# Two-layer transformer: banded attention, spatial gating, squared-ReLU feed-forward, split-precision products

A Trainium2 kernel in raw Bass, and a series of changes to it. Each change is traced through the code, then its result is given.

The kernel runs `DEPTH` layers over 512 tokens and 1024 features, each a mixing block of chunked banded attention and spatial gating followed by a feed-forward block in four quarters, and ends with a final norm. Weights stream through four slots: the sync engine loads `raw`, the scalar engine or GpSimd makes the rounded part `whi`, GpSimd makes the remainder `wlo`, and the tensor engine sums three products per chunk. PSUM banks 0 to 3 rotate over the projections, while banks 4 to 7 serve scores, transposes, gating and attended values, and some of the norm statistics. The vector engine evicts the projections and computes many of the elementwise steps, sharing buffers such as `sq` and `pp` with the scalar engine and reusing `kt` and `vt` in the gating. Each engine runs its own program, and only counted semaphores order them, with thresholds computed from the layer, quarter and position.

## The inputs

The reference program's inputs, by name, type and shape:

~~~text
x: float32 [1, 512, 1024]
norm_mix: float32 [2, 1024]
w_in: float32 [2, 1024, 1792]
sinks: float32 [2, 8]
w_s: float32 [2, 8, 128, 128]
b_s: float32 [2, 8, 128]
w_o: float32 [2, 1024, 1024]
norm_ffn: float32 [2, 1024]
w_up: float32 [2, 1024, 4096]
w_down: float32 [2, 4096, 1024]
norm_final: float32 [1024]
~~~

## The kernel

This version passes the check below. Parts that the changes do not touch are left out, as marked.

~~~python
from contextlib import ExitStack
import concourse.bass as bass
from concourse import mybir
F32 = mybir.dt.float32
F32R = mybir.dt.float32r
ALU = mybir.AluOpType
ACT = mybir.ActivationFunctionType
AX = mybir.AxisListType
P = 128
DEPTH = 2
SEQ = 512
D = 1024
KC = D // P
CHUNK = 64
NCH = SEQ // CHUNK
HD = 64
HQ = 8
NTOK = SEQ // P
GROUPS = 8
FF = 4 * D
QUARTERS = FF // D
EPS = 1e-6
GELU_C = 0.7978845608028654
GELU_A = 0.044715
LOWEST = -3.4028234663852886e38
GV_POS, K_POS, Q_POS, V_POS, U_POS, WO_POS, MLP_POS = 0, 4, 5, 9, 10, 14, 22
PER_QUARTER = 2 * KC
PER_LAYER = MLP_POS + QUARTERS * PER_QUARTER
SLOTS = 4
BANKS = 4
CREDIT = 4
OUT_BY_DVE = 5
WARM = 4
BY_POOL = 3
def slot_of(pos):
    return (pos - MLP_POS) % SLOTS
SLOT_USES = [sum(slot_of(i) == s for i in range(PER_LAYER)) for s in range(SLOTS)]
def landed_value(layer, pos):
    s = slot_of(pos)
    before = sum(slot_of(i) == s for i in range(pos))
    return (layer * SLOT_USES[s] + before + 1) * 16
def mlp_landed_value(layer, quad, s):
    before = sum(slot_of(i) == s for i in range(MLP_POS))
    return (layer * SLOT_USES[s] + before + quad + 1) * 16
def before_in_slot(pos):
    s = slot_of(pos)
    back = [i for i in range(pos) if slot_of(i) == s]
    return back[-1] if back else max(i for i in range(PER_LAYER) if slot_of(i) == s) - PER_LAYER
FM_PER_LAYER = PER_LAYER - K_POS
def fm_of(pos):
    return pos - K_POS
def bank_of(fm):
    return (fm + 2) % BANKS
def before_in_bank(fm):
    if fm >= BANKS:
        return fm - BANKS
    return max(j for j in range(FM_PER_LAYER) if bank_of(j) == bank_of(fm)) - FM_PER_LAYER
C_ORDER = (0, 2, 1, 3)
def build(nc, x, gains, weights, sinks, ws, bs, alibi, ident_in, out):
    with ExitStack() as ctx:
        def sb(name, shape, dt=F32):
            return ctx.enter_context(nc.sbuf_tensor(name, shape, dt))
        def sem(name):
            return ctx.enter_context(nc.semaphore(name))
# ... lines 65 to 107 left out
        bank = [ctx.enter_context(nc.psum_tensor(f"bank{i}", [P, 512], F32)) for i in range(8)]
# ... lines 109 to 173 left out
        out_stored = sem("out_stored")
        def sgu_bank(pr):
            return 4 + (pr + 2) % 4
        def mixbuf(pr):
            return (vt if pr % 2 else kt)[:, CHUNK:]
        def group_value(layer, pos):
            return layer * PER_LAYER + (pos + 1 + CREDIT)
        def evicted_value(layer, fm):
            return layer * FM_PER_LAYER + (fm + 1 + CREDIT)
        def final(m):
            return band[:, m // 2, (m % 2) * 4:(m % 2) * 4 + 4, :].rearrange("p n k -> p (n k)")
        block = ctx.enter_context(nc.Block())
        @block.sync
        def _(sp):
            def load(layer, pos, group):
                sp.wait_ge(wlo_ready, group_value(layer, before_in_slot(pos)))
                sp.dma_start(raw[:, slot_of(pos), :], weights[bass.ds(group, 1)].rearrange("a p f -> (a p) f")) \
                    .then_inc(raw_landed[slot_of(pos)], 16)
            with sp.Fori(0, DEPTH) as l:
                for pos in range(MLP_POS):
                    load(l, pos, l * PER_LAYER + pos)
                    if pos == 3:
                        lo, hi = slice(0, CHUNK), slice(CHUNK, P)
                        wl = ws[bass.ds(l, 1)].rearrange("a j g i -> (a j) g i")
                        sp.dma_start(wst[lo, :, :], wl[lo, :, :]).then_inc(gate_landed, 16)
                        sp.dma_start(wst[hi, :, CHUNK:P], wl[hi, :, CHUNK:P]).then_inc(gate_landed, 16)
                        for r in range(2):
                            src = bs[bass.ds(l, 1), r].rearrange("a c i -> a (c i)").broadcast_to([HD, 4 * P])
                            sp.dma_start(bsb[r * HD:(r + 1) * HD, :, :].rearrange("p c i -> p (c i)"), src) \
                                .then_inc(gate_landed, 16)
                with sp.Fori(0, QUARTERS * PER_QUARTER // SLOTS) as quad:
                    for s in range(SLOTS):
                        sp.wait_ge(wlo_ready, l * PER_LAYER + quad * SLOTS + (MLP_POS + s - SLOTS + 1 + CREDIT))
                        group = l * PER_LAYER + quad * SLOTS + (MLP_POS + s)
                        sp.dma_start(raw[:, s, :], weights[bass.ds(group, 1)].rearrange("a p f -> (a p) f")) \
                            .then_inc(raw_landed[s], 16)
            for m in range(OUT_BY_DVE):
                sp.wait_ge(out_ready, m + 1)
                sp.dma_start(out[m], final(m)).then_inc(out_stored, 16)
            sp.wait_ge(out_stored, 16 * KC)
        @block.gpsimd
        def _(pool):
            pool.memset(zero[:, :], 0.0).then_inc(zero_set, 1)
            pool.memset(eps[:, 0:1], EPS)
            pool.memset(eps[:, 1:2], 4 * EPS).then_inc(wlo_ready, CREDIT)
            for m in range(2, KC, 2):
                pool.dma_start(xt[:, m:m + 2, :], x[m:m + 2].rearrange("m p t -> p m t")).then_inc(x_landed[m // 2], 16)
            pool.wait_ge(zero_set, 1)
            def low(slot, cols, ready):
                pool.tensor_tensor(wlo[:, slot, cols], raw[:, slot, cols], whi[:, slot, cols], ALU.subtract) \
                    .then_inc(ready, 1)
            with pool.Fori(0, DEPTH) as l:
                for pos in range(MLP_POS):
                    s = slot_of(pos)
                    if pos < BY_POOL:
                        pool.wait_ge(raw_landed[s], landed_value(l, pos))
                        pool.wait_ge(group_done, group_value(l, before_in_slot(pos)))
                        parts = 2 if pos == 0 else 1
                        for h in range(parts):
                            cols = slice(h * (D // parts), (h + 1) * (D // parts))
                            pool.tensor_tensor(whi[:, s, cols], raw[:, s, cols],
                                               zero[:, :].broadcast_to([P, D // parts]), ALU.add) \
                                .then_inc(whi_by_pool, 1)
                            pool.wait_ge(whi_by_pool, l * (BY_POOL + 1) + (pos + 1 + (h if pos == 0 else 1)))
                            if h < parts - 1:
                                low(s, cols, half_ready)
                        low(s, cols, wlo_ready)
                    else:
                        pool.wait_ge(whi_ready, l * (PER_LAYER - BY_POOL) + (pos - BY_POOL + 1))
                        low(s, slice(0, D), wlo_ready)
                with pool.Fori(0, QUARTERS * PER_QUARTER // SLOTS) as quad:
                    for s in range(SLOTS):
                        pool.wait_ge(whi_ready, l * (PER_LAYER - BY_POOL) + quad * SLOTS + (MLP_POS + s - BY_POOL + 1))
                        low(s, slice(0, D), wlo_ready)
            pool.wait_ge(rbc_ready, 2 * DEPTH + 1)
            for m in range(OUT_BY_DVE, KC):
                pool.wait_ge(scaled_ready, m - OUT_BY_DVE + 1)
                pool.tensor_tensor(final(m), gv[:, m - OUT_BY_DVE, :], rbc[:, :], ALU.mult).then_inc(out_by_pool, 1)
        @block.tensor
        def _(pe):
            def products(pos, lay, q, hi, lo, before_chunk=None, order=range(KC)):
                s = slot_of(pos)
                o = bank[bank_of(fm_of(pos))][:, :]
                pe.wait_ge(wlo_ready, lay * PER_LAYER + q * PER_QUARTER + (pos + 1 + CREDIT))
                for kc in order:
                    if before_chunk:
                        before_chunk(kc)
                    wc = slice(kc * P, (kc + 1) * P)
                    pe.matmul(o, wlo[:, s, wc], hi[:, kc, :], start=(kc == order[0]), stop=False)
                    pe.matmul(o, whi[:, s, wc], hi[:, kc, :], start=False, stop=False)
                    mm = pe.matmul(o, whi[:, s, wc], lo[:, kc, :], start=False, stop=(kc == order[-1]))
                mm.then_inc(group_done, 1)
            def statistics(norm, columns):
                pe.wait_ge(sumsq_steps, norm * (KC - 1) + (KC - 1))
                for t in range(NTOK):
                    mm = pe.matmul(columns[:, t:t + 1], sumsq[:, t * P:(t + 1) * P], ones[:, 0:1],
                                   start=True, stop=True)
                mm.then_inc(stat_filled, 1)
            def spread(norm, row):
                for t in range(NTOK):
                    pe.wait_ge(diag_ready, norm * NTOK + (t + 1))
                    mm = pe.matmul(row[:, t * P:(t + 1) * P], ones[:, :], diag[:, t, :], start=True, stop=True)
                mm.then_inc(r_filled, 1)
            def bank_free(lay, fm):
                pe.wait_ge(evicted, evicted_value(lay, before_in_bank(fm)))
            pe.wait_ge(ones_set, 2)
            pe.wait_ge(diag_zeroed, 1)
            for i in range(WARM):
                pe.matmul(bank[7][:, :], ones[:, :], diag[:, :, :].rearrange("p t k -> p (t k)"),
                          start=True, stop=True)
            with pe.Fori(0, DEPTH) as l:
                for s4 in range(4):
                    pos = GV_POS + s4
                    s = slot_of(pos)
                    steps = [(t, b) for b in range(2) for t in range(NTOK)]
                    if s4 == 3:
                        steps.sort()
                    for t, b in steps:
# ... lines 292 to 297 left out
                        if t == 0:
                            pe.wait_ge(xlo_ready, l * (2 * KC) + (kc + 1))
                        o = bank[4 + t][:, :]
                        pe.matmul(o, xhi[:, kc, tok], wlo[:, s, wc], start=(kc == 0), stop=False)
                        pe.matmul(o, xhi[:, kc, tok], whi[:, s, wc], start=False, stop=False)
                        mm = pe.matmul(o, xlo[:, kc, tok], whi[:, s, wc], start=False, stop=(kc == KC - 1))
                        if s4 == 3 and b == 1 and t < NTOK - 1:
                            mm.then_inc(gv_done, 1)
                    mm.then_inc(group_done, 1)
                bank_free(l, 3)
                statistics(2 * l, bank[1])
                def project(pos, before_chunk=None):
                    fm = fm_of(pos)
                    if fm in (2, 3):
                        pe.wait_ge(rbc_ready, 2 * l + 1)
                    else:
                        bank_free(l, fm)
                    products(pos, l, 0, xhi, xlo, before_chunk)
                def scores(ci):
                    c = C_ORDER[ci]
                    half, tp = c // 2, c % 2
                    part = slice(half * HD, (half + 1) * HD)
                    pe.wait_ge(evicted, evicted_value(l, fm_of(Q_POS) + 2 * tp + 1))
                    for nh in range(2):
                        f = 2 * ci + nh
                        if f < 4:
                            pe.wait_ge(square_ready, l * 8 + (f + 1))
                        else:
                            pe.wait_ge(scores_taken, l * 8 + (f - 4 + 1))
                        for n in range(4 * nh, 4 * nh + 4):
                            mm = pe.matmul(bank[4 + f % 4][:, (n % 4) * P:(n % 4 + 1) * P],
                                           qt[part, n, 2 * tp:2 * tp + 2, :].rearrange("p t q -> p (t q)"),
                                           kt[part, n * CHUNK:n * CHUNK + P], start=True, stop=True)
                        mm.then_inc(scores_filled, 1)
                def turn_probs(ci):
                    c = C_ORDER[ci]
                    pe.wait_ge(probs_ready, l * 4 + (ci + 1))
                    for nh in range(2):
                        f = 2 * ci + nh
                        if ci == 0:
                            pe.wait_ge(scores_taken, l * 8 + (6 + nh + 1))
                        elif ci == 1:
                            pe.wait_ge(vband_taken, l * 2 + (nh + 1))
                        else:
                            pe.wait_ge(sgu_taken, l * 4 + (f - 4 + 1))
                        for n in range(4 * nh, 4 * nh + 4):
                            mm = pe.transpose(bank[4 + (f + 2) % 4][:, (n % 4) * P:(n % 4 + 1) * P],
                                              band[:, c, n, :], ident[:, :])
                        mm.then_inc(pt_filled, 1)
# ... lines 347 to 369 left out
                project(U_POS + 2)
                def mix_positions(pr):
                    pe.wait_ge(pt_taken, l * 8 + (pr + 1))
                    for t in range(NTOK):
                        for r in range(2):
                            g = 2 * pr + r
                            mm = pe.matmul(bank[sgu_bank(pr)][r * HD:(r + 1) * HD, t * P:(t + 1) * P],
                                           gv[:, t, g * HD:(g + 1) * HD], wst[:, g, :], start=True, stop=True)
                    mm.then_inc(sgu_filled, 1)
                pe.wait_ge(gate_landed, l * 64 + 64)
                pe.wait_ge(zeros_set, 1)
                pe.wait_ge(vn_ready, l * 4 + 4)
                for pr in range(4):
                    mix_positions(pr)
                def turn_others(kc):
                    if kc == 2:
                        turn_probs(2)
                    if kc == 5:
                        turn_probs(3)
                project(U_POS + 3, turn_others)
                pe.wait_ge(pt_taken, l * 8 + 8)
                for b in range(4):
                    for n in range(2 * b, 2 * b + 2):
                        for half in range(2):
                            part = slice(half * HD, (half + 1) * HD)
                            mm = pe.matmul(bank[4 + b][part, (n % 2) * 256:(n % 2 + 1) * 256],
                                           vband[:, n, part], band[:, 2 * half:2 * half + 2, n, :],
                                           start=True, stop=True)
                    mm.then_inc(pv_filled, 1)
                def mixed(kc):
                    if kc == 0:
                        pe.wait_ge(att_lo, l * 4 + 4)
                    if kc >= 4:
                        pe.wait_ge(sgu_lo, l * 4 + (kc - 4 + 1))
                for m in range(KC):
                    pos = WO_POS + m
                    bank_free(l, fm_of(pos))
                    products(pos, l, 0, ahi, alo, mixed if m == 0 else None, order=(4, 5, 6, 0, 1, 2, 3, 7))
                def mlp_group(q, pos, hi, lo, before_chunk=None):
                    pe.wait_ge(evicted, l * FM_PER_LAYER + q * PER_QUARTER + (fm_of(pos) - BANKS + 1 + CREDIT))
                    products(pos, l, q, hi, lo, before_chunk)
                def rest_of_quarter(q):
                    for m in range(1, KC):
                        mlp_group(q, MLP_POS + m, xhi, xlo)
                    for m in range(KC):
                        mlp_group(q, MLP_POS + KC + m, ahi, alo,
                                  (lambda kc: pe.wait_ge(hid_lo, l * (QUARTERS * KC) + q * KC + (kc + 1)))
                                  if m == 0 else None)
                def first_up(kc):
                    pe.wait_ge(xlo_ready, l * (2 * KC) + (KC + kc + 1))
                    if kc == KC - 1:
                        statistics(2 * l + 1, bank[4])
                mlp_group(0, MLP_POS, xhi, xlo, first_up)
                spread(2 * l + 1, bank[5])
                with pe.Fori(0, QUARTERS - 1) as q:
                    rest_of_quarter(q)
                    mlp_group(q, MLP_POS + PER_QUARTER, xhi, xlo)
                rest_of_quarter(QUARTERS - 1)
            statistics(2 * DEPTH, bank[4])
            spread(2 * DEPTH, bank[5])
        @block.scalar
        def _(act):
            def high(l, pos, q=0):
                s = slot_of(pos)
                if pos < MLP_POS:
                    act.wait_ge(raw_landed[s], landed_value(l, pos))
                    act.wait_ge(group_done, group_value(l, before_in_slot(pos)))
                else:
                    k = pos - MLP_POS
                    act.wait_ge(raw_landed[s], l * (16 * SLOT_USES[s]) + q * (16 * PER_QUARTER // SLOTS)
                                + mlp_landed_value(0, k // SLOTS, s))
                    act.wait_ge(group_done, l * PER_LAYER + q * PER_QUARTER
                                + (pos - SLOTS + 1 + CREDIT))
                act.activation(whi[:, s, :], raw[:, s, :], ACT.Copy).then_inc(whi_ready, 1)
            def norm_chunk(norm, m, gain_col):
                act.mul(xhi[:, m, :], xt[:, m, :], gain_col).then_inc(xhi_ready, 1)
                dst = sumsq[:, :] if m == 0 else sq[:, m % 2, :]
                if m >= 3:
                    act.wait_ge(sumsq_steps, norm * (KC - 1) + (m - 2))
                act.activation(dst, xt[:, m, :], ACT.Square).then_inc(sq_ready, 1)
            def std(norm, columns):
                act.activation(root[:, :], eps[:, 0:1], ACT.Sqrt)
                act.wait_ge(stat_filled, norm + 1)
                act.activation(rcol[:, :], columns[:, 0:NTOK], ACT.Sqrt, scale=1.0 / D, bias=eps[:, 0:1]) \
                    .then_inc(std_ready, 1)
            def take_spread(norm, row):
                act.wait_ge(r_filled, norm + 1)
                act.copy(rbc[:, :], row[:, :]).then_inc(rbc_ready, 1)
            act.dma_start(gain[:, :], gains).then_inc(gain_landed, 16)
            act.dma_start(xt[:, 0:2, :], x[0:2].rearrange("m p t -> p m t")).then_inc(x_landed[0], 16)
            act.wait_ge(wlo_ready, CREDIT)
            act.activation(root[:, :], eps[:, 0:1], ACT.Square)
            act.wait_ge(gain_landed, 16)
            for m in range(KC):
                act.wait_ge(x_landed[m // 2], 16)
                norm_chunk(0, m, gain[:, m:m + 1])
            act.dma_start(ident[:, :], ident_in).then_inc(const_landed, 16)
            act.dma_start(bias[:, :, :, :].rearrange("p c a k -> p (c a k)"), alibi).then_inc(const_landed, 16)
            for r in range(2):
                src = sinks[:, r].rearrange("(a l) c -> a (l c)", a=1).broadcast_to([HD, DEPTH * 4])
                act.dma_start(sink[r * HD:(r + 1) * HD, :], src).then_inc(const_landed, 16)
            with act.Fori(0, DEPTH) as l:
                def softmax(ci):
                    c = C_ORDER[ci]
                    act.wait_ge(negmax_ready, l * 4 + (ci + 1))
                    for n in range(NCH):
                        act.activation(band[:, c, n, :], band[:, c, n, :], ACT.Exp, bias=negmax[:, c, n:n + 1],
                                       accum_out=den[:, c, n:n + 1])
                    act.wait_ge(sinkarg_ready, l * 4 + (ci + 1))
                    act.activation(sinkexp[:, c, :], sinkarg[:, c, :], ACT.Exp).then_inc(exps_done, 1)
                def square_gate(t):
# ... lines 481 to 487 left out
                    act.activation(pp[:, t % 2, :], bank[4 + t][:, :], ACT.Square, scale=rcol[:, t:t + 1]) \
                        .then_inc(square_ready, 1)
                def tanh(k):
                    act.wait_ge(poly_ready, l * 8 + (k + 1))
                    act.activation(pp[:, k % 2, :], pp[:, k % 2, :], ACT.Tanh, scale=GELU_C * GELU_A) \
                        .then_inc(tanh_ready, 1)
                def centred_square(t):
                    act.wait_ge(centred, l * 4 + (t + 1))
                    if t >= 2:
                        act.wait_ge(gvar_ready, l * 4 + (t - 1))
                    act.activation(sq[:, t % 2, :], gv[:, t, :], ACT.Square).then_inc(csq_ready, 1)
                def take_turned(ci):
                    c = C_ORDER[ci]
                    for f in range(2 * ci, 2 * ci + 2):
                        act.wait_ge(pt_filled, l * 8 + (f + 1))
                        act.copy(band[:, c, 4 * (f % 2):4 * (f % 2) + 4, :],
                                 bank[4 + (f + 2) % 4][:, :].rearrange("p (n k) -> p n k", n=4)).then_inc(pt_taken, 1)
                def product_high(pr):
                    act.wait_ge(sgu_ready, l * 4 + (pr + 1))
                    act.copy(ahi[:, 4 + pr, :], sq[:, pr % 2, :]).then_inc(sgu_hi, 1)
                def gelu_square(c):
                    act.wait_ge(evicted, evicted_value(l, fm_of(U_POS) + c))
                    act.wait_ge(gelu_ready, l * 8 + (c + 3))
                    act.activation(pp[:, c % 2, :], z[:, c % 2, :], ACT.Square).then_inc(square_ready, 1)
                def gelu_u(c):
                    gelu_square(c)
                    tanh(4 + c)
# ... lines 515 to 551 left out
                high(l, 15)
                gelu_u(1)
                take_turned(0)
                take_turned(1)
                high(l, 16)
                gelu_u(2)
                product_high(0)
                product_high(1)
                take_turned(2)
                product_high(2)
                take_turned(3)
                def attended_high(b):
                    act.wait_ge(pv_filled, l * 4 + (b + 1))
                    act.copy(ahi[:, 0:4, b * P:(b + 1) * P].rearrange("p t (n q) -> p t n q", n=2),
                             bank[4 + b][:, :].rearrange("p (n t q) -> p t n q", n=2, t=4)).then_inc(att_hi, 1)
                gelu_square(3)
                attended_high(0)
                tanh(7)
                attended_high(1)
                attended_high(2)
                attended_high(3)
                product_high(3)
                high(l, 17)
                for m in range(KC):
                    act.wait_ge(evicted, evicted_value(l, fm_of(WO_POS + m)))
                    norm_chunk(2 * l + 1, m, gain[:, bass.ds(l * (2 * KC) + (KC + m), 1)])
                    high(l, WO_POS + m + 4)
                def hidden_high(q, m):
                    act.wait_ge(hid_ready, l * (QUARTERS * KC) + q * KC + (m + 1))
                    act.copy(ahi[:, m % KC, :], pp[:, m % 2, :]).then_inc(hid_hi, 1)
                    high(l, MLP_POS + m + 4, q)
                def rest_of_quarter(q, last):
                    for m in range(1, KC):
                        hidden_high(q, m)
                    for m in range(KC):
                        if last:
                            act.wait_ge(evicted, l * FM_PER_LAYER + q * PER_QUARTER
                                        + (fm_of(MLP_POS + KC + m) + 1 + CREDIT))
                            norm_chunk(2 * l + 2, m, gain[:, bass.ds(l * (2 * KC) + (2 * KC + m), 1)])
                        if not last or m < KC - 4:
                            high(l, MLP_POS + KC + m + 4, q)
                def next_first(q):
                    act.wait_ge(hid_ready, l * (QUARTERS * KC) + q * KC + (KC + 1))
                    act.copy(ahi[:, 0, :], pp[:, 0, :]).then_inc(hid_hi, 1)
                    high(l, MLP_POS + PER_QUARTER + 4, q)
                std(2 * l + 1, bank[4])
                take_spread(2 * l + 1, bank[5])
                hidden_high(0, 0)
                with act.Fori(0, QUARTERS - 1) as q:
                    rest_of_quarter(q, False)
                    next_first(q)
                rest_of_quarter(QUARTERS - 1, True)
            for m in range(OUT_BY_DVE, KC):
                g = gain[:, 2 * DEPTH * KC + m:2 * DEPTH * KC + m + 1]
                act.mul(gv[:, m - OUT_BY_DVE, :], xt[:, m, :], g).then_inc(scaled_ready, 1)
            std(2 * DEPTH, bank[4])
            take_spread(2 * DEPTH, bank[5])
            for m in range(OUT_BY_DVE, KC):
                act.wait_ge(out_by_pool, m - OUT_BY_DVE + 1)
                act.dma_start(out[m], final(m)).then_inc(out_stored, 16)
        @block.vector
        def _(dve):
            def norm_low(norm, m, gain_col):
                dve.wait_ge(xhi_ready, norm * KC + (m + 1))
                dve.scalar_tensor_tensor(xlo[:, m, :], xt[:, m, :], gain_col, xhi[:, m, :],
                                         ALU.mult, ALU.subtract).then_inc(xlo_ready, 1)
            def add_square(norm, m):
                if m >= 1:
                    dve.wait_ge(sq_ready, norm * KC + (m + 1))
                    if m >= 2:
                        dve.wait_ge(sumsq_steps, norm * (KC - 1) + (m - 1))
                    dve.tensor_tensor(sumsq[:, :], sumsq[:, :], sq[:, m % 2, :], ALU.add).then_inc(sumsq_steps, 1)
            def rms(norm):
                dve.wait_ge(std_ready, norm + 1)
                dve.reciprocal(rcol[:, :], rcol[:, :]).then_inc(rcol_ready, 1)
                dve.wait_ge(rcol_ready, norm + 1)
                for t in range(NTOK):
                    dve.tensor_scalar(diag[:, t, :], ident[:, :], rcol[:, t:t + 1], None, ALU.mult) \
                        .then_inc(diag_ready, 1)
            dve.memset(wst[P // 2:P, :, 0:P // 2], 0.0).then_inc(zeros_set, 1)
            dve.memset(diag[:, :, :], 0.0).then_inc(diag_zeroed, 1)
            dve.memset(ones[:, :], 1.0).then_inc(ones_set, 1)
            dve.memset(kt[:, 0:CHUNK], 0.0).then_inc(ones_set, 1)
            dve.memset(vt[:, 0:CHUNK], 0.0).then_inc(group_done, CREDIT)
            dve.memset(sinkarg[:, :, :], 0.0).then_inc(evicted, CREDIT)
            dve.wait_ge(gain_landed, 16)
            for m in range(KC):
                dve.wait_ge(x_landed[m // 2], 16)
# ... lines 640 to 642 left out
            with dve.Fori(0, DEPTH) as l:
                def scaled(pos, dst):
                    by_chunk = lambda ap: ap.rearrange("p (n q) -> p n q", n=NCH)
                    dve.wait_ge(group_done, group_value(l, pos))
                    dve.tensor_tensor(dst, by_chunk(bank[bank_of(fm_of(pos))][:, :]), by_chunk(rbc[:, :]),
                                      ALU.mult).then_inc(evicted, 1)
                def scores(ci):
                    c = C_ORDER[ci]
                    for f in range(2 * ci, 2 * ci + 2):
                        dve.wait_ge(scores_filled, l * 8 + (f + 1))
                        src = bank[4 + f % 4]
                        first = 1 if f % 2 == 0 else 0
                        if first:
                            dve.scalar_tensor_tensor(band[:, c, 0, :], src[:, 0:P], HD ** -0.5, bias[:, c, 1, :],
                                                     ALU.mult, ALU.add)
                        n0 = 4 * (f % 2)
                        dve.scalar_tensor_tensor(
                            band[:, c, n0 + first:n0 + 4, :],
                            src[:, first * P:].rearrange("p (n k) -> p n k", k=P), HD ** -0.5,
                            bias[:, c, 0:1, :].broadcast_to([P, 4 - first, P]), ALU.mult, ALU.add) \
                            .then_inc(scores_taken, 1)
                    dve.wait_ge(scores_taken, l * 8 + (2 * ci + 2))
                    dve.tensor_reduce(rowmax[:, c, :], band[:, c, :, :], AX.X, ALU.max).then_inc(rowmax_ready, 1)
                    dve.wait_ge(rowmax_ready, l * 4 + (ci + 1))
                    s_col = sink_now[:, c:c + 1]
                    dve.tensor_scalar(negmax[:, c, :], rowmax[:, c, :], s_col, -1.0, ALU.max, ALU.mult) \
                        .then_inc(negmax_ready, 1)
                    dve.wait_ge(negmax_ready, l * 4 + (ci + 1))
                    dve.tensor_scalar(sinkarg[:, c, :], negmax[:, c, :], s_col, None, ALU.add).then_inc(sinkarg_ready, 1)
                def normalise(ci):
                    c = C_ORDER[ci]
# ... lines 674 to 678 left out
                    dve.tensor_tensor(band[:, c, :, :], band[:, c, :, :],
                                      rden[:, c, :].rearrange("p (n a) -> p n a", a=1).broadcast_to([P, NCH, P]),
                                      ALU.mult).then_inc(probs_ready, 1)
                def poly(k):
                    dve.wait_ge(square_ready, l * 8 + (k + 1))
                    dve.scalar_tensor_tensor(pp[:, k % 2, :], pp[:, k % 2, :], 1.0 / GELU_A, z[:, k % 2, :],
                                             ALU.add, ALU.mult).then_inc(poly_ready, 1)
                def gate(k, dst):
                    dve.wait_ge(tanh_ready, l * 8 + (k + 1))
                    dve.scalar_tensor_tensor(dst, pp[:, k % 2, :], 1.0, z[:, k % 2, :],
                                             ALU.add, ALU.mult).then_inc(gelu_ready, 1)
                def by_group(ap):
                    return ap.rearrange("p (g c) -> p g c", g=GROUPS)
                def centre(t):
                    dve.wait_ge(gelu_ready, l * 8 + (t + 1))
                    dve.tensor_reduce(gsum[:, t, :], by_group(gv[:, t, :]), AX.X, ALU.add).then_inc(gsum_ready, 1)
                    dve.wait_ge(gsum_ready, l * 4 + (t + 1))
                    dve.scalar_tensor_tensor(
                        by_group(gv[:, t, :]), gsum[:, t, :].rearrange("p (g a) -> p g a", a=1).broadcast_to([P, GROUPS, HD]),
                        -1.0 / HD, by_group(gv[:, t, :]), ALU.mult, ALU.add).then_inc(centred, 1)
                def variance(t):
                    dve.wait_ge(csq_ready, l * 4 + (t + 1))
                    dve.tensor_reduce(gvar[:, t, :], by_group(sq[:, t % 2, :]), AX.X, ALU.add).then_inc(gvar_ready, 1)
                def normed_gates():
                    dve.wait_ge(gstd_ready, l + 1)
                    dve.reciprocal(grstd[:, :, :], grstd[:, :, :]).then_inc(grstd_ready, 1)
                    dve.wait_ge(grstd_ready, l + 1)
                    for t in range(NTOK):
                        dve.tensor_tensor(by_group(gv[:, t, :]), by_group(gv[:, t, :]),
                                          grstd[:, t, :].rearrange("p (g a) -> p g a", a=1).broadcast_to([P, GROUPS, HD]),
                                          ALU.mult).then_inc(vn_ready, 1)
                def take(ap):
                    return ap.rearrange("p (n q) -> p n q", n=NCH)
                dve.tensor_copy(sink_now[:, :], sink[:, bass.ds(l * 4, 4)]).then_inc(sink_taken, 1)
                rms(2 * l)
                dve.wait_ge(sink_taken, l + 1)
# ... lines 715 to 754 left out
                gate(6, ut[:, 2, :])
                def sgu_low(pr):
                    dve.wait_ge(sgu_hi, l * 4 + (pr + 1))
                    dve.tensor_tensor(alo[:, 4 + pr, :], sq[:, pr % 2, :], ahi[:, 4 + pr, :], ALU.subtract) \
                        .then_inc(sgu_lo, 1)
                def mixed(pr):
                    dve.wait_ge(sgu_filled, l * 4 + (pr + 1))
                    dve.tensor_tensor(mixbuf(pr).rearrange("p (t i) -> p t i", t=NTOK),
                                      bank[sgu_bank(pr)][:, :].rearrange("p (t i) -> p t i", t=NTOK),
                                      bsb[:, pr:pr + 1, :].broadcast_to([P, NTOK, P]), ALU.add).then_inc(sgu_taken, 1)
                def product(pr):
                    dve.wait_ge(gelu_ready, l * 8 + (4 + pr + 1))
                    dve.wait_ge(sgu_taken, l * 4 + (pr + 1))
                    dve.scalar_tensor_tensor(sq[:, pr % 2, :], mixbuf(pr), 0.5, ut[:, pr, :],
                                             ALU.mult, ALU.mult).then_inc(sgu_ready, 1)
                def attended_low(b):
                    dve.wait_ge(att_hi, l * 4 + (b + 1))
                    a = slice(b * P, (b + 1) * P)
                    dve.tensor_tensor(alo[:, 0:4, a].rearrange("p t (n q) -> p t n q", n=2),
                                      bank[4 + b][:, :].rearrange("p (n t q) -> p t n q", n=2, t=4),
                                      ahi[:, 0:4, a].rearrange("p t (n q) -> p t n q", n=2),
                                      ALU.subtract).then_inc(att_lo, 1)
                mixed(0)
                mixed(1)
                product(0)
                product(1)
                sgu_low(0)
                mixed(2)
                sgu_low(1)
                mixed(3)
                product(2)
                sgu_low(2)
                scaled(U_POS + 3, take(z[:, 1, :]))
                poly(7)
                attended_low(0)
                gate(7, ut[:, 3, :])
                attended_low(1)
                product(3)
                attended_low(2)
                attended_low(3)
                sgu_low(3)
                def residual(q, pos, m):
                    dve.wait_ge(group_done, l * PER_LAYER + q * PER_QUARTER + (pos + 1 + CREDIT))
                    dve.tensor_tensor(xt[:, m, :], bank[bank_of(fm_of(pos))][:, :], xt[:, m, :], ALU.add) \
                        .then_inc(evicted, 1)
                def ffn_low(m):
                    norm_low(2 * l + 1, m, gain[:, bass.ds(l * (2 * KC) + (KC + m), 1)])
                def next_norm(m):
                    add_square(2 * l + 2, m)
                    norm_low(2 * l + 2, m, gain[:, bass.ds(l * (2 * KC) + (2 * KC + m), 1)])
# ... lines 805 to 813 left out
                def hidden_low(q, m):
                    dve.wait_ge(hid_hi, l * (QUARTERS * KC) + q * KC + (m + 1))
                    dve.tensor_tensor(alo[:, m % KC, :], pp[:, m % 2, :], ahi[:, m % KC, :], ALU.subtract) \
                        .then_inc(hid_lo, 1)
                def hidden(q, m, low_before=None):
                    pos = MLP_POS + m if m < KC else MLP_POS + PER_QUARTER
                    dve.wait_ge(group_done, l * PER_LAYER + q * PER_QUARTER + (pos + 1 + CREDIT))
# ... lines 821 to 825 left out
                    dve.scalar_tensor_tensor(pp[:, m % 2, :], z[:, m % 2, :], 0.0, z[:, m % 2, :],
                                             ALU.max, ALU.mult).then_inc(hid_ready, 1)
                def rest_of_quarter(q, last):
                    for m in range(1, KC):
                        hidden(q, m, m - 1)
                    hidden_low(q, KC - 1)
                    for m in range(KC):
                        residual(q, MLP_POS + KC + m, m)
                        if last and m >= 1:
                            next_norm(m - 1)
                    if last:
                        next_norm(KC - 1)
# ... lines 838 to 840 left out
                with dve.Fori(0, QUARTERS - 1) as q:
                    rest_of_quarter(q, False)
                    hidden(q, KC)
                rest_of_quarter(QUARTERS - 1, True)
            rms(2 * DEPTH)
            dve.wait_ge(rbc_ready, 2 * DEPTH + 1)
            for m in range(OUT_BY_DVE):
                g = gain[:, 2 * DEPTH * KC + m:2 * DEPTH * KC + m + 1]
                dve.scalar_tensor_tensor(final(m), xt[:, m, :], g, rbc[:, :], ALU.mult, ALU.mult).then_inc(out_ready, 1)
def kernel(**inputs):
    import numpy as np
    import concourse.bacc as bacc
    from concourse.bass_utils import run_bass_kernel_spmd as run
    a = {k: np.asarray(v) for k, v in inputs.items()}
    L = DEPTH
    qw, kvw, sw = HQ * HD, 2 * HD, GROUPS * HD
    rows = lambda w: w.reshape(L, KC, P, -1)
    tiles = lambda w: rows(w).reshape(L, KC, P, -1, P).transpose(0, 3, 2, 1, 4).reshape(L, -1, P, D)
    w_in = a["w_in"]
    q_cols = w_in[:, :, :qw].reshape(L, D, 2, 4, HD).transpose(0, 1, 3, 2, 4).reshape(L, D, qw)
    at = [qw, qw + kvw, qw + 2 * kvw, qw + 2 * kvw + sw, qw + 2 * kvw + 2 * sw]
    k_cols, v_cols, u_cols, gv_cols = (w_in[:, :, s:e] for s, e in zip(at, at[1:]))
    gv_part = rows(gv_cols).reshape(L, 4, 2, P, sw).transpose(0, 1, 3, 2, 4).reshape(L, 4, P, D)
    w_o = a["w_o"]
    att_rows = w_o[:, :qw].reshape(L, 2, 4, HD, D).transpose(0, 2, 1, 3, 4).reshape(L, qw, D)
    wo = np.concatenate([att_rows, w_o[:, qw:]], axis=1)
    up = tiles(a["w_up"]).reshape(L, QUARTERS, KC, P, D)
    down = a["w_down"].reshape(L, QUARTERS, KC, P, KC, P).transpose(0, 1, 4, 3, 2, 5).reshape(L, QUARTERS, KC, P, D)
    mlp = np.concatenate([up, down], axis=2).reshape(L, -1, P, D)
    stream = np.concatenate([gv_part, tiles(k_cols), tiles(q_cols), tiles(v_cols), tiles(u_cols), tiles(wo), mlp],
                            axis=1).reshape(L * PER_LAYER, P, D)
    norms = np.stack([a["norm_mix"][0], a["norm_ffn"][0], a["norm_mix"][1], a["norm_ffn"][1], a["norm_final"]])
    dist = np.abs(np.arange(CHUNK)[:, None] + CHUNK - np.arange(P)[None, :])
    alibi = np.zeros((2, CHUNK, 4, 2, P), np.float32)
    for c in range(4):
        for r in range(2):
            head = 4 * (c // 2) + 2 * (c % 2) + r
            alibi[r, :, c, 0] = alibi[r, :, c, 1] = -(2.0 ** (-8.0 * (head + 1) / HQ)) * dist
    alibi[:, :, :, 1, :CHUNK] = LOWEST
    arrays = {
        "x_in": a["x"][0].T.reshape(KC, P, SEQ),
        "gains_in": norms.reshape(5, KC, P).transpose(2, 0, 1).reshape(P, 5 * KC),
        "weights_in": stream,
        "sinks_in": a["sinks"].reshape(L, 4, 2).transpose(2, 0, 1),
        "ws_in": a["w_s"].transpose(0, 3, 1, 2),
        "bs_in": a["b_s"].reshape(L, 4, 2, P).transpose(2, 0, 1, 3),
        "alibi_in": alibi.reshape(P, 8 * P),
        "ident_in": np.eye(P, dtype=np.float32),
    }
    arrays = {k: np.ascontiguousarray(v) for k, v in arrays.items()}
    nc = bacc.Bacc("TRN2", target_bir_lowering=False, num_devices=1)
    ap = {k: nc.dram_tensor(k, v.shape, mybir.dt.from_np(v.dtype), kind="ExternalInput").ap()
          for k, v in arrays.items()}
    out = nc.dram_tensor("out_t", (KC, P, SEQ), F32, kind="ExternalOutput").ap()
    build(nc, ap["x_in"], ap["gains_in"], ap["weights_in"], ap["sinks_in"].rearrange("r l c -> l r c"), ap["ws_in"],
          ap["bs_in"].rearrange("r l c i -> l r c i"), ap["alibi_in"], ap["ident_in"], out)
    r = run(nc, [arrays], core_ids=[0])
    return np.ascontiguousarray(r.results[0]["out_t"].reshape(D, SEQ).T).reshape(1, SEQ, D)
~~~

## The check

Each version is built for the chip and then run in the instruction-level simulator with its race detector on. The run must end, and the outputs must be finite and agree with the reference within bounds. A version can fail by a data race (a PSUM bank conflict among them), a semaphore race, a deadlock, NaN or inf, wrong values, a read of memory that it has not written, or a refusal by the build. The simulator fills memory that was never written with NaN and refuses most reads of bytes that still belong to an earlier tile.

## Change 1, to the kernel above

~~~diff
--- before.py
+++ after.py
@@ -404,7 +404,7 @@
                 for m in range(KC):
                     pos = WO_POS + m
                     bank_free(l, fm_of(pos))
-                    products(pos, l, 0, ahi, alo, mixed if m == 0 else None, order=(4, 5, 6, 0, 1, 2, 3, 7))
+                    products(pos, l, 0, ahi, alo, mixed if m == 0 else None, order=(4, 5, 6, 7, 0, 1, 2, 3))
                 def mlp_group(q, pos, hi, lo, before_chunk=None):
                     pe.wait_ge(evicted, l * FM_PER_LAYER + q * PER_QUARTER + (fm_of(pos) - BANKS + 1 + CREDIT))
                     products(pos, l, q, hi, lo, before_chunk)
@@ -415,11 +415,8 @@
                         mlp_group(q, MLP_POS + KC + m, ahi, alo,
                                   (lambda kc: pe.wait_ge(hid_lo, l * (QUARTERS * KC) + q * KC + (kc + 1)))
                                   if m == 0 else None)
-                def first_up(kc):
-                    pe.wait_ge(xlo_ready, l * (2 * KC) + (KC + kc + 1))
-                    if kc == KC - 1:
-                        statistics(2 * l + 1, bank[4])
-                mlp_group(0, MLP_POS, xhi, xlo, first_up)
+                mlp_group(0, MLP_POS, xhi, xlo, lambda kc: pe.wait_ge(xlo_ready, l * (2 * KC) + (KC + kc + 1)))
+                statistics(2 * l + 1, bank[4])
                 spread(2 * l + 1, bank[5])
                 with pe.Fori(0, QUARTERS - 1) as q:
                     rest_of_quarter(q)
~~~

The change makes each attention-output product run its chunks in the order 4 to 7, then 0 to 3, and moves the second norm's `statistics` from inside the first up projection to after it. Two things are to be checked: whether `mixed` still waits on `sgu_lo` and `att_lo` before every `ahi` and `alo` chunk read, and whether `bank[4]` is free when `statistics` writes it and `std` still receives `stat_filled`.

`products` calls `mixed` before every chunk of the group `m == 0`. In the new order chunks 4 to 7 wait for `sgu_lo` at `l * 4` plus 1, 2, 3 and 4, and chunk 0 then waits for `att_lo` at `l * 4 + 4`. Each `sgu_low` follows its `sgu_hi` and each `att_lo` its `att_hi`, so the eight increments cover all of `ahi` and `alo`, and groups 1 to 7 stand behind these waits. `start` falls on chunk 4 and `stop` on chunk 3, the ends of `order`. The producers need only tensor work issued earlier.

`bank[4]` last held the values that `attended_high(0)` and `attended_low(0)` read; the wait on `att_lo` has passed both. Position 22 accumulates in `bank[0]`. `statistics` already stood behind the eighth `xlo_ready` wait; now only the three matmuls of chunk 7 come between, and they wait on nothing. It still adds one to `stat_filled` before `spread` starts, and the `high` calls ahead of `std` need no group beyond position 21. `std` receives its count.

Verdict: it passes the check.

Result: the version passed the check.

## Change 2, to the kernel above

~~~diff
--- before.py
+++ after.py
@@ -29,7 +29,7 @@
 SLOTS = 4
 BANKS = 4
 CREDIT = 4
-OUT_BY_DVE = 5
+OUT_BY_POOL = 3
 WARM = 4
 BY_POOL = 3
 def slot_of(pos):
@@ -207,8 +207,8 @@
                         group = l * PER_LAYER + quad * SLOTS + (MLP_POS + s)
                         sp.dma_start(raw[:, s, :], weights[bass.ds(group, 1)].rearrange("a p f -> (a p) f")) \
                             .then_inc(raw_landed[s], 16)
-            for m in range(OUT_BY_DVE):
-                sp.wait_ge(out_ready, m + 1)
+            for m in range(OUT_BY_POOL, KC):
+                sp.wait_ge(out_ready, m - OUT_BY_POOL + 1)
                 sp.dma_start(out[m], final(m)).then_inc(out_stored, 16)
             sp.wait_ge(out_stored, 16 * KC)
         @block.gpsimd
@@ -246,9 +246,9 @@
                         pool.wait_ge(whi_ready, l * (PER_LAYER - BY_POOL) + quad * SLOTS + (MLP_POS + s - BY_POOL + 1))
                         low(s, slice(0, D), wlo_ready)
             pool.wait_ge(rbc_ready, 2 * DEPTH + 1)
-            for m in range(OUT_BY_DVE, KC):
-                pool.wait_ge(scaled_ready, m - OUT_BY_DVE + 1)
-                pool.tensor_tensor(final(m), gv[:, m - OUT_BY_DVE, :], rbc[:, :], ALU.mult).then_inc(out_by_pool, 1)
+            for m in range(OUT_BY_POOL):
+                pool.wait_ge(scaled_ready, m + 1)
+                pool.tensor_tensor(final(m), gv[:, m, :], rbc[:, :], ALU.mult).then_inc(out_by_pool, 1)
         @block.tensor
         def _(pe):
             def products(pos, lay, q, hi, lo, before_chunk=None, order=range(KC)):
@@ -281,6 +281,9 @@
             for i in range(WARM):
                 pe.matmul(bank[7][:, :], ones[:, :], diag[:, :, :].rearrange("p t k -> p (t k)"),
                           start=True, stop=True)
+            def keep_warm(count):
+                for i in range(count):
+                    pe.matmul(bank[7][:, 0:P], ones[:, :], ident[:, :], start=True, stop=True)
             with pe.Fori(0, DEPTH) as l:
                 for s4 in range(4):
                     pos = GV_POS + s4
@@ -384,7 +387,7 @@
                 def turn_others(kc):
                     if kc == 2:
                         turn_probs(2)
-                    if kc == 5:
+                    if kc == 6:
                         turn_probs(3)
                 project(U_POS + 3, turn_others)
                 pe.wait_ge(pt_taken, l * 8 + 8)
@@ -425,7 +428,9 @@
                     rest_of_quarter(q)
                     mlp_group(q, MLP_POS + PER_QUARTER, xhi, xlo)
                 rest_of_quarter(QUARTERS - 1)
+            keep_warm(9)
             statistics(2 * DEPTH, bank[4])
+            keep_warm(4)
             spread(2 * DEPTH, bank[5])
         @block.scalar
         def _(act):
@@ -441,12 +446,17 @@
                     act.wait_ge(group_done, l * PER_LAYER + q * PER_QUARTER
                                 + (pos - SLOTS + 1 + CREDIT))
                 act.activation(whi[:, s, :], raw[:, s, :], ACT.Copy).then_inc(whi_ready, 1)
-            def norm_chunk(norm, m, gain_col):
+            def norm_chunk(norm, m, gain_col, square_first=False):
+                def square():
+                    if m >= 3:
+                        act.wait_ge(sumsq_steps, norm * (KC - 1) + (m - 2))
+                    act.activation(dst, xt[:, m, :], ACT.Square).then_inc(sq_ready, 1)
+                dst = sumsq[:, :] if m == 0 else sq[:, m % 2, :]
+                if square_first:
+                    square()
                 act.mul(xhi[:, m, :], xt[:, m, :], gain_col).then_inc(xhi_ready, 1)
-                dst = sumsq[:, :] if m == 0 else sq[:, m % 2, :]
-                if m >= 3:
-                    act.wait_ge(sumsq_steps, norm * (KC - 1) + (m - 2))
-                act.activation(dst, xt[:, m, :], ACT.Square).then_inc(sq_ready, 1)
+                if not square_first:
+                    square()
             def std(norm, columns):
                 act.activation(root[:, :], eps[:, 0:1], ACT.Sqrt)
                 act.wait_ge(stat_filled, norm + 1)
@@ -587,7 +597,7 @@
                         if last:
                             act.wait_ge(evicted, l * FM_PER_LAYER + q * PER_QUARTER
                                         + (fm_of(MLP_POS + KC + m) + 1 + CREDIT))
-                            norm_chunk(2 * l + 2, m, gain[:, bass.ds(l * (2 * KC) + (2 * KC + m), 1)])
+                            norm_chunk(2 * l + 2, m, gain[:, bass.ds(l * (2 * KC) + (2 * KC + m), 1)], m == KC - 1)
                         if not last or m < KC - 4:
                             high(l, MLP_POS + KC + m + 4, q)
                 def next_first(q):
@@ -601,13 +611,13 @@
                     rest_of_quarter(q, False)
                     next_first(q)
                 rest_of_quarter(QUARTERS - 1, True)
-            for m in range(OUT_BY_DVE, KC):
+            for m in range(OUT_BY_POOL):
                 g = gain[:, 2 * DEPTH * KC + m:2 * DEPTH * KC + m + 1]
-                act.mul(gv[:, m - OUT_BY_DVE, :], xt[:, m, :], g).then_inc(scaled_ready, 1)
+                act.mul(gv[:, m, :], xt[:, m, :], g).then_inc(scaled_ready, 1)
             std(2 * DEPTH, bank[4])
             take_spread(2 * DEPTH, bank[5])
-            for m in range(OUT_BY_DVE, KC):
-                act.wait_ge(out_by_pool, m - OUT_BY_DVE + 1)
+            for m in range(OUT_BY_POOL):
+                act.wait_ge(out_by_pool, m + 1)
                 act.dma_start(out[m], final(m)).then_inc(out_stored, 16)
         @block.vector
         def _(dve):
@@ -759,6 +769,8 @@
                         .then_inc(sgu_lo, 1)
                 def mixed(pr):
                     dve.wait_ge(sgu_filled, l * 4 + (pr + 1))
+                    if pr >= 2:
+                        dve.wait_ge(sgu_ready, l * 4 + (pr - 1))
                     dve.tensor_tensor(mixbuf(pr).rearrange("p (t i) -> p t i", t=NTOK),
                                       bank[sgu_bank(pr)][:, :].rearrange("p (t i) -> p t i", t=NTOK),
                                       bsb[:, pr:pr + 1, :].broadcast_to([P, NTOK, P]), ALU.add).then_inc(sgu_taken, 1)
@@ -778,11 +790,11 @@
                 mixed(1)
                 product(0)
                 product(1)
+                mixed(2)
+                mixed(3)
                 sgu_low(0)
-                mixed(2)
+                product(2)
                 sgu_low(1)
-                mixed(3)
-                product(2)
                 sgu_low(2)
                 scaled(U_POS + 3, take(z[:, 1, :]))
                 poly(7)
@@ -844,7 +856,7 @@
                 rest_of_quarter(QUARTERS - 1, True)
             rms(2 * DEPTH)
             dve.wait_ge(rbc_ready, 2 * DEPTH + 1)
-            for m in range(OUT_BY_DVE):
+            for m in range(OUT_BY_POOL, KC):
                 g = gain[:, 2 * DEPTH * KC + m:2 * DEPTH * KC + m + 1]
                 dve.scalar_tensor_tensor(final(m), xt[:, m, :], g, rbc[:, :], ALU.mult, ALU.mult).then_inc(out_ready, 1)
 def kernel(**inputs):
~~~

The change swaps which output chunks go to which engine, adds `keep_warm` matmuls, squares one chunk first, and moves `mixed(2)` and `mixed(3)` ahead of `sgu_low(0)` with a wait on `sgu_ready`. Two things are to be checked: whether that wait's values guarantee that `product` has finished reading `mixbuf` before its reuse, and whether `product(2)` overwrites `sq` only after `product_high(0)` and `sgu_low(0)` have read it.

`product(0)` reads `kt` through `mixbuf(0)`, `product(1)` reads `vt`, and each adds one to `sgu_ready`, four per layer. `mixed(2)` writes `kt` behind `l * 4 + 1` and `mixed(3)` writes `vt` behind `l * 4 + 2`. Those counts are this layer's first and second products, so `mixbuf` is free.

`product(2)` writes `sq[:, 0, :]`, which `product(0)` filled and which has two readers. `product_high(0)` is covered, because `sgu_low(0)` stands ahead on the vector queue and waits for `sgu_hi` at `l * 4 + 1`. The other reader is `sgu_low(0)` itself, now directly ahead of `product(2)`. The waits of `product(2)` are `gelu_ready` at `l * 8 + 7`, given by `gate(6, ut[:, 2, :])`, and `sgu_taken` at `l * 4 + 3`, given by `mixed(2)`. Both givers now stand before `sgu_low(0)`, so both counts can be reached while it still reads. It announces completion only through `sgu_lo`, on which `product(2)` does not wait. The Trainium skill's VectorE page says the drain between vector instructions is no data fence, so the write to `sq` is unordered.

Verdict: it fails with a data race.

Result: the version failed with a data race.

~~~text
RaceCondition: Single-core race (core 0)
WRITE(sq) without proper synchronization with prior op READ(sq) which is DVE instruction #110, but this WRITE is only synchronized with DVE instructions through #108.
Prior Instruction I-3703 : DVE TensorTensor wait:S[sgu_hi]>=R[DVE_tmp_3508] out=[dt.float32r@alo_set+2048:[[4096, 128], [1, 512]]] in=[dt.float32@sq_set:[[1024, 128], [1, 512]], dt.float32r@ahi_set+2048:[[4096, 128], [1, 512]]] op=AluOpType.subtract  update:S[sgu_lo]++1
[cut]
~~~

## Change 3, to the kernel above

~~~diff
--- before.py
+++ after.py
@@ -29,7 +29,7 @@
 SLOTS = 4
 BANKS = 4
 CREDIT = 4
-OUT_BY_DVE = 5
+OUT_BY_POOL = 3
 WARM = 4
 BY_POOL = 3
 def slot_of(pos):
@@ -207,8 +207,8 @@
                         group = l * PER_LAYER + quad * SLOTS + (MLP_POS + s)
                         sp.dma_start(raw[:, s, :], weights[bass.ds(group, 1)].rearrange("a p f -> (a p) f")) \
                             .then_inc(raw_landed[s], 16)
-            for m in range(OUT_BY_DVE):
-                sp.wait_ge(out_ready, m + 1)
+            for m in range(OUT_BY_POOL, KC):
+                sp.wait_ge(out_ready, m - OUT_BY_POOL + 1)
                 sp.dma_start(out[m], final(m)).then_inc(out_stored, 16)
             sp.wait_ge(out_stored, 16 * KC)
         @block.gpsimd
@@ -246,9 +246,9 @@
                         pool.wait_ge(whi_ready, l * (PER_LAYER - BY_POOL) + quad * SLOTS + (MLP_POS + s - BY_POOL + 1))
                         low(s, slice(0, D), wlo_ready)
             pool.wait_ge(rbc_ready, 2 * DEPTH + 1)
-            for m in range(OUT_BY_DVE, KC):
-                pool.wait_ge(scaled_ready, m - OUT_BY_DVE + 1)
-                pool.tensor_tensor(final(m), gv[:, m - OUT_BY_DVE, :], rbc[:, :], ALU.mult).then_inc(out_by_pool, 1)
+            for m in range(OUT_BY_POOL):
+                pool.wait_ge(scaled_ready, m + 1)
+                pool.tensor_tensor(final(m), gv[:, m, :], rbc[:, :], ALU.mult).then_inc(out_by_pool, 1)
         @block.tensor
         def _(pe):
             def products(pos, lay, q, hi, lo, before_chunk=None, order=range(KC)):
@@ -281,6 +281,9 @@
             for i in range(WARM):
                 pe.matmul(bank[7][:, :], ones[:, :], diag[:, :, :].rearrange("p t k -> p (t k)"),
                           start=True, stop=True)
+            def keep_warm(count):
+                for i in range(count):
+                    pe.matmul(bank[7][:, 0:P], ones[:, :], ident[:, :], start=True, stop=True)
             with pe.Fori(0, DEPTH) as l:
                 for s4 in range(4):
                     pos = GV_POS + s4
@@ -384,7 +387,7 @@
                 def turn_others(kc):
                     if kc == 2:
                         turn_probs(2)
-                    if kc == 5:
+                    if kc == 6:
                         turn_probs(3)
                 project(U_POS + 3, turn_others)
                 pe.wait_ge(pt_taken, l * 8 + 8)
@@ -425,7 +428,9 @@
                     rest_of_quarter(q)
                     mlp_group(q, MLP_POS + PER_QUARTER, xhi, xlo)
                 rest_of_quarter(QUARTERS - 1)
+            keep_warm(9)
             statistics(2 * DEPTH, bank[4])
+            keep_warm(4)
             spread(2 * DEPTH, bank[5])
         @block.scalar
         def _(act):
@@ -441,12 +446,17 @@
                     act.wait_ge(group_done, l * PER_LAYER + q * PER_QUARTER
                                 + (pos - SLOTS + 1 + CREDIT))
                 act.activation(whi[:, s, :], raw[:, s, :], ACT.Copy).then_inc(whi_ready, 1)
-            def norm_chunk(norm, m, gain_col):
+            def norm_chunk(norm, m, gain_col, square_first=False):
+                def square():
+                    if m >= 3:
+                        act.wait_ge(sumsq_steps, norm * (KC - 1) + (m - 2))
+                    act.activation(dst, xt[:, m, :], ACT.Square).then_inc(sq_ready, 1)
+                dst = sumsq[:, :] if m == 0 else sq[:, m % 2, :]
+                if square_first:
+                    square()
                 act.mul(xhi[:, m, :], xt[:, m, :], gain_col).then_inc(xhi_ready, 1)
-                dst = sumsq[:, :] if m == 0 else sq[:, m % 2, :]
-                if m >= 3:
-                    act.wait_ge(sumsq_steps, norm * (KC - 1) + (m - 2))
-                act.activation(dst, xt[:, m, :], ACT.Square).then_inc(sq_ready, 1)
+                if not square_first:
+                    square()
             def std(norm, columns):
                 act.activation(root[:, :], eps[:, 0:1], ACT.Sqrt)
                 act.wait_ge(stat_filled, norm + 1)
@@ -587,7 +597,7 @@
                         if last:
                             act.wait_ge(evicted, l * FM_PER_LAYER + q * PER_QUARTER
                                         + (fm_of(MLP_POS + KC + m) + 1 + CREDIT))
-                            norm_chunk(2 * l + 2, m, gain[:, bass.ds(l * (2 * KC) + (2 * KC + m), 1)])
+                            norm_chunk(2 * l + 2, m, gain[:, bass.ds(l * (2 * KC) + (2 * KC + m), 1)], m == KC - 1)
                         if not last or m < KC - 4:
                             high(l, MLP_POS + KC + m + 4, q)
                 def next_first(q):
@@ -601,13 +611,13 @@
                     rest_of_quarter(q, False)
                     next_first(q)
                 rest_of_quarter(QUARTERS - 1, True)
-            for m in range(OUT_BY_DVE, KC):
+            for m in range(OUT_BY_POOL):
                 g = gain[:, 2 * DEPTH * KC + m:2 * DEPTH * KC + m + 1]
-                act.mul(gv[:, m - OUT_BY_DVE, :], xt[:, m, :], g).then_inc(scaled_ready, 1)
+                act.mul(gv[:, m, :], xt[:, m, :], g).then_inc(scaled_ready, 1)
             std(2 * DEPTH, bank[4])
             take_spread(2 * DEPTH, bank[5])
-            for m in range(OUT_BY_DVE, KC):
-                act.wait_ge(out_by_pool, m - OUT_BY_DVE + 1)
+            for m in range(OUT_BY_POOL):
+                act.wait_ge(out_by_pool, m + 1)
                 act.dma_start(out[m], final(m)).then_inc(out_stored, 16)
         @block.vector
         def _(dve):
@@ -778,11 +788,11 @@
                 mixed(1)
                 product(0)
                 product(1)
+                mixed(2)
+                mixed(3)
                 sgu_low(0)
-                mixed(2)
+                product(2)
                 sgu_low(1)
-                mixed(3)
-                product(2)
                 sgu_low(2)
                 scaled(U_POS + 3, take(z[:, 1, :]))
                 poly(7)
@@ -844,7 +854,7 @@
                 rest_of_quarter(QUARTERS - 1, True)
             rms(2 * DEPTH)
             dve.wait_ge(rbc_ready, 2 * DEPTH + 1)
-            for m in range(OUT_BY_DVE):
+            for m in range(OUT_BY_POOL, KC):
                 g = gain[:, 2 * DEPTH * KC + m:2 * DEPTH * KC + m + 1]
                 dve.scalar_tensor_tensor(final(m), xt[:, m, :], g, rbc[:, :], ALU.mult, ALU.mult).then_inc(out_ready, 1)
 def kernel(**inputs):
~~~

The change swaps which output chunks go to which engine, adds `keep_warm` matmuls, squares one chunk first, and moves `mixed(2)` and `mixed(3)` ahead of `sgu_low(0)`. Two things are to be checked: whether every reader of `bank[7]` has finished before `keep_warm` writes it, and whether `product(0)` and `product(1)` are known to have finished reading `mixbuf` when `mixed(2)` and `mixed(3)` overwrite it.

In the last layer `bank[7]` last holds the attended values of `b = 3`, read by `attended_high(3)` and `attended_low(3)`. The tensor engine waits for `att_lo` at `l * 4 + 4` before chunk 0 of the first output group, and later work there uses banks 0 to 5. `keep_warm` stands after the loop, so `bank[7]` is free.

`product(0)` reads `kt` through `mixbuf(0)`, and `mixed(2)` writes it. The vector queue now runs `product(0)`, `product(1)`, `mixed(2)`. The only wait of `mixed(2)` is `sgu_filled` at `l * 4 + 3`, from `mix_positions(2)`, which waits on `pt_taken` and not on any product. `product(1)` waits for `sgu_taken` at `l * 4 + 2`, which proves the vector queue only through `mixed(1)`. Completion of `product(0)` travels by `sgu_ready` to `product_high(0)` and returns as `sgu_hi` in `sgu_low(0)`, now behind `mixed(2)`. The write to `kt` is unordered with the read.

`mixed(3)` treats `vt` likewise, and `product(2)` overwrites `sq` with no wait covering `sgu_low(0)`; both stand later in the queue, so `kt` is met first.

Verdict: it fails with a data race.

Result: the version failed with a data race.

~~~text
RaceCondition: Single-core race (core 0)
WRITE(kt) without proper synchronization with prior op READ(kt) which is DVE instruction #106, but this WRITE is only synchronized with DVE instructions through #105.
Prior Instruction I-3692 : DVE TensorScalarPtr wait:S[sgu_taken]>=R[DVE_tmp_3508] out=[dt.float32@sq_set:[[1024, 128], [1, 512]]] in=[dt.float32@kt_set+64:[[576, 128], [1, 512]], 0.5, dt.float32@ut_set:[[2048, 128], [1, 512]]] op0=AluOpType.mult reverse0=False op1=AluOpType.mult reverse1=False apply_transpose=False is_tensor_scalar_addr=False is_scalar_tensor_tensor=True is_tensor_tensor_scan=False negate_second_output=False  update:S[sgu_ready]++1
[cut]
~~~

## Change 4, to the kernel above

~~~diff
--- before.py
+++ after.py
@@ -270,8 +270,8 @@
                                    start=True, stop=True)
                 mm.then_inc(stat_filled, 1)
             def spread(norm, row):
+                pe.wait_ge(diag_ready, norm + 1)
                 for t in range(NTOK):
-                    pe.wait_ge(diag_ready, norm * NTOK + (t + 1))
                     mm = pe.matmul(row[:, t * P:(t + 1) * P], ones[:, :], diag[:, t, :], start=True, stop=True)
                 mm.then_inc(r_filled, 1)
             def bank_free(lay, fm):
~~~

The change replaces the per-tile waits on `diag_ready` in `spread` with a single wait for `norm + 1` ahead of the four matmuls. Two things are to be checked: whether reaching `norm + 1` means that `rms` has written all four tiles of `diag` for that norm, and whether `rms` of the next norm cannot overwrite `diag` before these matmuls have read it.

`rms` loops over `NTOK`, which is 4, and each `dve.tensor_scalar(diag[:, t, :], ident[:, :], rcol[:, t:t + 1], None, ALU.mult)` adds one to `diag_ready`. Norm `n` therefore raises the count from `4n` to `4n + 4`, one tile at a time. `spread` now waits only for `norm + 1`. For norm 0 that is 1, reached when `diag[:, 0, :]` alone is written. The matmul of `t = 1` reads `diag[:, 1, :]`, whose write brings the count to 2, and no wait stands before it. The engines run independently, so it can read the zeros left by `dve.memset(diag[:, :, :], 0.0)`. For norm 1 the threshold 2 is below the 4 already counted, so even tile 0 is unguarded; norm 0 comes first.

The other direction holds. The next `rms` begins with `dve.wait_ge(std_ready, norm + 1)`, and `std` waits for a `statistics` that the tensor engine issues after this `spread`. The Trainium skill's TensorE page states that matmuls complete in program order, so the old tiles have been read. The fault is the unordered read of the second tile.

Verdict: it fails with a data race.

Result: the version failed with a data race.

~~~text
RaceCondition: Single-core race (core 0)
READ(diag) without proper synchronization with prior op WRITE(diag) which is DVE instruction #25, but this READ is only synchronized with DVE instructions through #24.
Prior Instruction I-3446 : DVE TensorScalarPtr out=[dt.float32@diag_set+128:[[512, 128], [1, 128]]] in=[dt.float32@ident_set:[[128, 128], [1, 128]], dt.float32@rcol_set+1:[[4, 128], [1, 1]]] op0=AluOpType.mult reverse0=False op1=AluOpType.bypass reverse1=False apply_transpose=False is_tensor_scalar_addr=False is_scalar_tensor_tensor=False is_tensor_tensor_scan=False negate_second_output=False  update:S[diag_ready]++1
[cut]
~~~
